# A change to a kernel

A Trainium2 kernel in Tile. Each change is traced through the code before it is run; then its result is given, and at the end why.

## The inputs

From the reference program:

~~~python
D_MODEL = 1024
BATCH = 1
SEQ = 256
DEPTH = 2
N_META = 16
MIX_WIDTH = D_MODEL
HEAD_DIM = 64
SB_WIDTH = MIX_WIDTH // 4
SB_HEADS = SB_WIDTH // HEAD_DIM
SB_BLOCK = 128
DN_WIDTH = MIX_WIDTH // 4
DN_HEADS = DN_WIDTH // HEAD_DIM
DN_CONV = 4
DN_CHUNK = 64
S5_WIDTH = MIX_WIDTH - SB_WIDTH - DN_WIDTH
S5_GROUP = 16
S5_GROUPS = S5_WIDTH // S5_GROUP
S5_STATE = 64
D_FF = ((8 * D_MODEL // 3 + 127) // 128) * 128
IN_SPLITS = (SB_WIDTH, SB_WIDTH, SB_WIDTH, 3 * DN_WIDTH, DN_WIDTH, DN_HEADS, DN_HEADS, S5_WIDTH)
IN_WIDTH = sum(IN_SPLITS)
EPS = 1e-6
kernel_name = 'hymba_sb_deltanet_s5_macaron'
_first_inputs = setup_inputs
_narrow_inputs = setup_inputs
~~~

The reference program's inputs, by name, type and shape:

~~~text
x: float32 [1, 256, 1024]
meta_tokens: float32 [16, 1024]
ffn1_norm: float32 [2, 1024]
ffn1_w_gate: float32 [2, 1024, 2816]
ffn1_w_up: float32 [2, 1024, 2816]
ffn1_w_down: float32 [2, 2816, 1024]
mix_norm: float32 [2, 1024]
w_in: float32 [2, 1024, 2312]
sb_out_norm: float32 [2, 64]
dn_conv_w: float32 [2, 4, 768]
dn_a_log: float32 [2, 4]
dn_dt_bias: float32 [2, 4]
dn_out_norm: float32 [2, 64]
s5_a_re: float32 [2, 32, 64]
s5_a_im: float32 [2, 32, 64]
s5_log_dt: float32 [2, 32]
s5_b_re: float32 [2, 32, 64, 16]
s5_b_im: float32 [2, 32, 64, 16]
s5_c_re: float32 [2, 32, 16, 64]
s5_c_im: float32 [2, 32, 16, 64]
s5_d: float32 [2, 512]
s5_w_glu: float32 [2, 512, 512]
s5_b_glu: float32 [2, 512]
s5_out_norm: float32 [2, 512]
w_out: float32 [2, 1024, 1024]
ffn2_norm: float32 [2, 1024]
ffn2_w_gate: float32 [2, 1024, 2816]
ffn2_w_up: float32 [2, 1024, 2816]
ffn2_w_down: float32 [2, 2816, 1024]
final_norm: float32 [1024]
~~~

## The kernel

This version passes the check below. Parts that the changes do not touch are left out, as marked.

~~~python
import math
from contextlib import ExitStack
from itertools import chain
import concourse.bass as bass
import concourse.tile as tile
from concourse import mybir
from concourse._compat import with_exitstack
F32 = mybir.dt.float32
F32R = mybir.dt.float32r
BF16 = mybir.dt.bfloat16
I32 = mybir.dt.int32
AF = mybir.ActivationFunctionType
ALU = mybir.AluOpType
AX = mybir.AxisListType
PSUM = bass.MemoryType.PSUM
P = 128
NMETA = 16
SEQ = 256
T = NMETA + SEQ
TP = 288
D = 1024
NB = D // P
F = 2816
NF = F // P
INW = 2312
DEPTH = 2
NQ = 16
NCH = T // 4
EPS = 1e-6
MAGIC = 12582912.0
TWO_PI = 6.283185
NEG = -1e30
TOK = ((0, 128), (128, 128), (256, 16))
SA, SB = 1, 1
MIX = "C2 C3 U0 g U1 g g U2 g g g U3 g Q0 p0 p1 Q1 t0 p2 p3 K0 i t1 K1 a a t2 C0 a a i C1 i t3 a a i C4 i a a i C5 l i " \
      "y0 V0 i y1 V1 i y2 Z0 y3 Z1 v r r r r x r r x r n a r r r r a m S4 S6 o S0 S2"
NBUF = (3, 2, 3)
LO_POOL = 5
SET_SILU = "silu_and_others"
SET_LNEXP = "natural_log_exp_and_others"
SET_GELU = "gelu_apprx_tanh_and_others"
def bc(ap, axis, n):
    return ap.unsqueeze(axis).to_broadcast([*ap.shape[:axis], n, *ap.shape[axis:]])
def f32(ap):
    return ap.bitcast(F32)
class Trunk:
    def __init__(self, ctx, tc, a, out):
        self.ctx, self.tc, self.nc, self.a, self.out = ctx, tc, tc.nc, a, out
        pool = lambda n, b, **k: ctx.enter_context(tc.tile_pool(name=n, bufs=b, **k))
# ... lines 50 to 59 left out
    def psum(self, tag, nm):
        return self.ps.tile([P, 512], F32, tag=tag, name=nm, bufs=2)
    def order(self, after, before):
        self.tc.add_manual_dep(
            after, before.name,
            mybir.DependencyInfo(mybir.DependencyClass.NoSync, mybir.DependencyReason.DATA),
            reason="activation tables",
        )
    def phase(self, name):
        if name == self.set:
            return
        self.set = name
        i = self.nc.scalar.preload_act_table_set(name)
        i = getattr(i, "ins", i)
        for p in self.since:
            self.order(i, p)
        if not self.since and self.load_ins is not None:
            self.order(i, self.load_ins)
        self.since = []
        self.load_ins = i
    def act(self, out, in_, func, **k):
        i = self.nc.scalar.activation(out, in_, func, **k)
        i = getattr(i, "ins", i)
        if self.load_ins is not None:
            self.order(i, self.load_ins)
        self.since.append(i)
    def rsqrt(self, out, x, **k):
        self.act(out, x, AF.Ln, **k)
        self.act(out, out, AF.Exp, scale=-0.5)
    def newton(self, r, x, t, n=1, bias=0.0):
        V = self.nc.vector
        V.scalar_tensor_tensor(t, x, n * bias, r, op0=ALU.add, op1=ALU.mult)
        V.scalar_tensor_tensor(t, t, -0.5 / n, r, op0=ALU.mult, op1=ALU.mult)
        i = V.scalar_tensor_tensor(r, t, 1.5, r, op0=ALU.add, op1=ALU.mult)
        self.last_root = getattr(i, "ins", i)
    def weights(self, src, kn, cols, tiles=None):
        nc = self.nc
        n = kn * cols
        view = lambda t: t[:, :n].rearrange("p (k f) -> p k f", k=kn)
        r = self.raw.tile([P, 1088], F32, tag="raw", name="raw")
        for s, c0, c1 in src if isinstance(src, list) else [(src, 0, cols)]:
            nc.sync.dma_start(view(r)[:, :, c0:c1], s.rearrange("(k p) f -> p k f", p=P))
        h, l = tiles or (self.wsp.tile([P, 1088], F32R, tag=f"w{i}", name=f"w{i}", bufs=NBUF["hl".index(i)]) for i in "hl")
        nc.scalar.activation(h[:, :n], r[:, :n], AF.Copy)
        nc.vector.tensor_tensor(l[:, :n], r[:, :n], f32(h[:, :n]), op=ALU.subtract)
        return view(h), view(l)
    def mm3(self, p, wh, wl, xh, xl, first, last):
        mm = self.nc.tensor.matmul
        mm(p, wh, xh, start=first, stop=False)
        mm(p, wh, xl, start=False, stop=False)
        mm(p, wl, xh, start=False, stop=last)
# ... lines 111 to 127 left out
    def project(self, *args):
        g = self.project_g(*args)
        while True:
            try:
                next(g)
            except StopIteration as e:
                return e.value
    def start(self):
        nc, c = self.nc, self.const
        V, G = nc.vector, nc.gpsimd
        with self.tc.tile_pool(name="mk", bufs=1) as t:
            J, I = (t.tile([P, P], I32, name=n) for n in ("mJ0", "mI0"))
            G.iota(J, [[0, P]], base=0, channel_multiplier=1)
            G.iota(I, [[1, P]], base=0, channel_multiplier=0)
            self.ident = c.tile([P, P], F32, name="ident")
            V.tensor_tensor(self.ident, J, I, op=ALU.is_equal)
            self.eps = c.tile([P, 1], F32, name="eps")
            G.memset(self.eps, EPS)
            self.ones = c.tile([P, P], F32, name="ones")
# ... lines 147 to 153 left out
    def masks(self, t):
        nc, c = self.nc, self.const
        V, G, PE = nc.vector, nc.gpsimd, nc.tensor
        mk = lambda nm, sh=[P, P], d=F32: c.tile(sh, d, name=nm)
        tmp = lambda nm, d=F32: t.tile([P, 4, P], d, tag=nm, name=f"mk{nm}")
        it = tmp("VB0", I32)
        J, I, Js, Is = (it[:, i] for i in range(4))
        ft, gt = tmp("VB1"), tmp("CT")
        G.iota(J, [[0, P]], base=0, channel_multiplier=1)
        G.iota(I, [[1, P]], base=0, channel_multiplier=0)
# ... lines 164 to 166 left out
        V.tensor_tensor(self.triI, J, I, op=ALU.is_le)
        V.tensor_tensor(self.sl, J, I, op=ALU.is_gt)
        V.tensor_tensor(self.nsufI, J, I, op=ALU.is_ge)
        V.tensor_scalar(self.nsufI, self.nsufI, -1.0, None, op0=ALU.mult)
        su = ft[:, 0]
        V.tensor_tensor(su, J, I, op=ALU.is_lt)
        EQ = {3: mk("bd3"), 4: ft[:, 1], 5: ft[:, 2], 6: mk("bd6")}
# ... lines 174 to 193 left out
        V.tensor_tensor(self.triBD, self.triI, EQ[5], op=ALU.mult)
        V.tensor_tensor(self.slBD, self.sl, EQ[5], op=ALU.mult)
        yield
        self.negl = mk("negl", [P, P], BF16)
        V.tensor_scalar(self.negl, self.sl, NEG, None, op0=ALU.mult)
# ... lines 199 to 202 left out
        self.TTf = mk("TTf", [P, 8, P])
# ... lines 204 to 210 left out
        G.iota(ii, [[1, NCH]], base=0, channel_multiplier=0)
# ... lines 212 to 216 left out
    def load_gain(self, t):
        g = t.tile([NB, P], F32, name="gain0")
        self.nc.scalar.dma_start(g, self.a["ffn1_norm"][0].rearrange("(b p) -> b p", p=P))
        p = self.psum("c", "pgain")
        self.nc.tensor.transpose(p[:, :NB], g, self.ident[:NB, :NB])
        self.gain1 = self.const.tile([P, NB], F32, name="gain1")
        self.nc.vector.tensor_copy(self.gain1, p[:, :NB])
    def load_params(self, prm):
        nc, a, c = self.nc, self.a, self.const
        q = nc.sync
        row = 0
        at = {}
        for nm, pat in (("ffn1_norm", "l (b p) -> (l b) p"), ("mix_norm", "l (b p) -> (l b) p"),
                        ("ffn2_norm", "l (b p) -> (l b) p"), ("s5_out_norm", "l (b p) -> (l b) p"),
                        ("s5_b_glu", "l (b p) -> (l b) p"), ("dn_conv_w", "l k (b p) -> (l k b) p")):
# ... lines 232 to 236 left out
        for nm in ("dn_out_norm", "sb_out_norm"):
# ... lines 238 to 241 left out
        self.prm = c.tile([P, row], F32, name="prm")
# ... lines 243 to 250 left out
        self.dng = g("dn_out_norm", pat="p (l b) -> p l b", l=DEPTH)
# ... lines 252 to 254 left out
    def finish_params(self, t, sel):
        nc, a, c = self.nc, self.a, self.const
        V, PE = nc.vector, nc.tensor
        r = t.tile([1, 2, DEPTH, 4], F32, name="rowp")
        q = t.tile([4, 2, DEPTH], F32, name="colp")
# ... lines 260 to 267 left out
        gp = c.tile([P, 2, DEPTH, 9], F32, name="gatep")
        pv = p[:, :16].rearrange("p (i l h) -> p i l h", i=2, l=DEPTH)
# ... lines 270 to 275 left out
    def load_x(self):
        nc = self.nc
        self.xT = self.res.tile([P, NB, T], F32, name="xT")
        self.xh = self.res.tile([P, NB, T], F32R, name="xh")
        self.xl = self.res.tile([P, NB, T], F32R, name="xl")
        with self.tc.tile_pool(name="xin", bufs=1, reuse_waits="tile") as xp:
            parts = (("meta_tokens", 0, 0, 16), ("x", 0, 16, 128), ("x", 128, 144, 128))
            ts = {}
            def load(h):
                for i, (src, s0, t0, n) in enumerate(parts):
                    t = xp.tile([P, 512], F32, name=f"xin{i}{h}")
                    s = self.a[src] if src == "meta_tokens" else self.a[src][0]
                    nc.sync.dma_start(t[:n, :], s[s0:s0 + n, 512 * h:512 * h + 512])
                    ts[h, i] = t, t0, n
# ... lines 290 to 299 left out
    def norm_begin(self, name, l):
        self.gt = self.gain[name][:, l]
        self.acc = None
    def split(self, x, b, t0=0):
        g, h = self.gt[:, b:b + 1], self.xh[:, b, t0:]
        self.nc.scalar.activation(h, x, AF.Copy, scale=g)
        self.nc.vector.scalar_tensor_tensor(self.xl[:, b, t0:], x, g, f32(h), op0=ALU.mult, op1=ALU.subtract)
    def square(self, b, late, t0=0, pool=None):
        nc = self.nc
        sq = (pool or self.small).tile([P, T], F32, tag="sq", name="sq", bufs=4 if pool else 2)
        nc.scalar.activation(sq[:, t0:], self.xT[:, b, t0:], AF.Square)
        if self.acc is None:
            self.acc = sq
        else:
            acc = self.small.tile([P, T], F32, tag="acc", name="acc", bufs=2)
            e = nc.vector if late else nc.gpsimd
            e.tensor_tensor(acc[:, t0:], self.acc[:, t0:], sq[:, t0:], op=ALU.add)
            self.acc = acc
    def norm_block(self, b, late, t0=0):
        with self.tc.high_priority(0):
            self.split(self.xT[:, b, t0:], b, t0)
            self.square(b, late, t0)
    def rms(self, acc, n, t0, out, tag="c"):
        PE = self.nc.tensor
        p = self.psum(tag, "pms")
        PE.matmul(p[:, t0:T], self.ones, acc[:, t0:T], start=True, stop=True)
        self.rsqrt(out[:, t0:], p[:, t0:T], scale=1.0 / n, bias=self.eps)
        t = self.small.tile([P, T], F32, tag="nt", name="nt", bufs=1)
        self.newton(out[:, t0:], p[:, t0:T], t[:, t0:], n, EPS)
    def norm_end(self, t0=0):
        if self.acc is None:
            return
        self.R = self.small.tile([P, T], F32, tag="R", name="R", bufs=1)
        with self.tc.high_priority(0):
            self.phase(SET_LNEXP)
            self.rms(self.acc, D, t0, self.R)
            self.acc = None
            self.phase(SET_SILU)
    def ffn(self, which, l, nxt):
        nc, a = self.nc, self.a
        V, G, PE = nc.vector, nc.gpsimd, nc.tensor
# ... lines 341 to 343 left out
        N = T - t0
        self.norm_end(t0)
        R = self.R[:, t0:]
        with ExitStack() as es:
            hp = es.enter_context(self.tc.tile_pool(name="ffn", bufs=1, reuse_waits="tile"))
            hh = hp.tile([P, NF, T], F32R, name="hh")
            hl = hp.tile([P, NF, T], F32R, name="hl")
# ... lines 351 to 355 left out
            for c in range(F // 256):
# ... lines 357 to 359 left out
                for j in range(2):
                    f = c * 2 + j
                    g1 = hp.tile([P, T], F32, tag="g1", name="g1", bufs=2)[:, :N]
# ... lines 363 to 365 left out
                    h = hp.tile([P, T], F32, tag="h", name="h", bufs=2)[:, :N]
# ... lines 367 to 398 left out
    def tokens_out(self, tmp):
        nc = self.nc
        self.gfin = tmp.tile([P, D], F32, name="gfin")
        nc.sync.dma_start(self.gfin, self.a["final_norm"].unsqueeze(0).to_broadcast([P, D]))
        self.xtok = [tmp.tile([P, D], F32, name=f"xtok{i}") for i in range(2)]
        yield
        for half in range(2):
# ... lines 406 to 413 left out
    def down_last(self, wd, hh, hl, tmp):
        nc = self.nc
        V, G, A, PE = nc.vector, nc.gpsimd, nc.scalar, nc.tensor
        self.phase(SET_LNEXP)
        pd = [[self.psum(t, "pd") for _ in range(2)] for t in "ab"]
        def products(f, h, lo, i, es=(0, 1)):
            ts = slice(i * P, i * P + P)
            for e in es:
                for w, x in ((h, hh), (h, hl), (lo, hh)):
                    PE.matmul(pd[i][e], x[:, f, ts], w[:, 0, e * 512:e * 512 + 512],
                              start=f == 0 and w is h and x is hh, stop=f == NF - 1 and w is lo)
# ... lines 425 to 437 left out
        for i in range(2):
            ss = tmp.tile([P, 2], F32, tag="ss", name="ss", bufs=2)
            R, R2, t = (tmp.tile([P, 1], F32, tag=f"f{n}", name=f"f{n}", bufs=2) for n in "rRt")
            x = self.xtok[i]
            for e in range(2):
                es = slice(e * 512, e * 512 + 512)
                V.scalar_tensor_tensor(x[:, es], pd[i][e], 0.5, x[:, es], op0=ALU.mult, op1=ALU.add)
                j = tmp.tile([P, 512], F32, tag="junk", name="junk", bufs=1)
# ... lines 446 to 462 left out
    def exp_acc(self, o, x, shape, nm, pool):
        V = self.nc.vector
        t = lambda n, d=F32: pool.tile(shape, d, tag=f"ea{nm}{n}", name=f"ea{n}", bufs=1)
# ... lines 466 to 468 left out
        V.tensor_scalar(k, k, MAGIC, None, op0=ALU.subtract)
# ... lines 470 to 476 left out
        V.tensor_scalar(k, k, 127.0, 8388608.0, op0=ALU.add, op1=ALU.mult)
        V.tensor_copy(ki, k)
        V.tensor_tensor(o, pl, ki.bitcast(F32), op=ALU.mult)
    def s5_alloc(self):
        c, G = self.const, self.nc.gpsimd
        self.W1 = [c.tile([P, NQ, P], F32, name=f"W1{i}") for i in range(2)]
        self.W2 = [c.tile([P, NQ, 4, 2, 16], F32, name=f"W2{i}") for i in range(2)]
        self.M0 = c.tile([P, NQ, P], F32, name="M0")
        for t in self.W2:
            G.memset(t, 0.0)
        self.cs = c.tile([P, NQ, NCH], F32, name="cs")
        self.sn = c.tile([P, NQ, NCH], F32, name="sn")
        self.dec = c.tile([P, NQ, NCH], F32, name="dec")
        self.quarter = c.tile([P, 1], F32, name="quarter")
        G.memset(self.quarter, 1.5707964)
    def s5_tables(self, l, tmp):
        nc, a = self.nc, self.a
        V, G, PE = nc.vector, nc.gpsimd, nc.tensor
        G.memset(self.M0, 0.0)
        def small(nm):
            return tmp.tile([P, NQ], F32, tag=f"s_{nm}", name=nm, bufs=1)
        def tt(o, x, y, op, e=V):
            e.tensor_tensor(o, x, y, op=op)
            return o
        def frac(o, src, t):
            V.tensor_scalar(t, src, MAGIC, MAGIC, op0=ALU.add, op1=ALU.subtract)
            tt(o, src, t, ALU.subtract)
            V.tensor_scalar(o, o, 0.5, -0.5, op0=ALU.min, op1=ALU.max)
            return o
        pin = tmp.tile([NQ, 3, P], F32, tag="scr", name="pin", bufs=2)
        nc.sync.dma_start(pin[:, 0, :], a["s5_a_re"][l].rearrange("(q g) p -> q (g p)", g=2))
        nc.sync.dma_start(pin[:, 1, :], a["s5_a_im"][l].rearrange("(q g) p -> q (g p)", g=2))
        ld = tmp.tile([NQ, 2], F32, name="ld")
# ... lines 510 to 515 left out
        prm = tmp.tile([P, 3, NQ], F32, name="prm")
# ... lines 517 to 524 left out
        V.tensor_scalar(q4, r, 0.25, None, op0=ALU.add)
# ... lines 526 to 532 left out
        V.tensor_scalar(ex, ex, 1.0, None, op0=ALU.subtract)
# ... lines 534 to 541 left out
        mk = tmp.tile([P, NQ], I32, name="mk")
# ... lines 543 to 545 left out
        V.tensor_scalar(e1, em, 1.0, None, op0=ALU.add)
# ... lines 547 to 549 left out
        pw = tmp.tile([P, 2, 5, NQ], F32, name="pw")
# ... lines 551 to 584 left out
        V.tensor_scalar(q4, r, 4.0, None, op0=ALU.mult)
        frac(r4, q4, t)
        V.tensor_scalar(byrow(r4h), pairs(r4), 6144.0, 6144.0, op0=ALU.add, op1=ALU.subtract)
        tt(byrow(r4l), pairs(r4), byrow(r4h), ALU.subtract)
        scratch = lambda nm, sh: tmp.tile(sh, F32, tag="scr", name=nm, bufs=2)
        br = tmp.tile([P, NQ, 16], F32, tag="Ck0", name="br")
        bi = tmp.tile([P, NQ, 16], F32, tag="Ck1", name="bi")
# ... lines 592 to 594 left out
        def whole(o, src, x, shift=0.0):
            V.tensor_scalar(x, src, shift, MAGIC, op0=ALU.add, op1=ALU.add)
            V.scalar_tensor_tensor(o, x, MAGIC, src, op0=ALU.subtract, op1=ALU.subtract)
# ... lines 598 to 613 left out
        Bb = tmp.tile([P, 2, NQ, 16], F32, name="Bb")
# ... lines 615 to 623 left out
        CT = tmp.tile([P, 2, NQ, 16], F32, tag="CT", name="CT")
# ... lines 625 to 635 left out
        half = [slice(64 * g, 64 * g + 64) for g in range(2)]
        power = lambda o, qs, k0, n: bc(pw[:, o, k0:k0 + n, qs].rearrange("p k q -> p q k"), 3, 16)
        every = slice(0, NQ)
        nai = tmp.tile([P, 5, NQ], F32, name="nai")
# ... lines 640 to 655 left out
        dd = tmp.tile([32, NQ], F32, name="dd")
        with nc.allow_non_contiguous_dma(reason="small parameters"):
            nc.sync.dma_start(dd, a["s5_d"][l].rearrange("(q r) -> r q", r=32))
        VB = [tmp.tile([P, 8, 4, 2, 16], F32, tag=f"VB{o}", name=f"VB{o}") for o in range(2)]
        Ck = [tmp.tile([P, 8, 4, 16], F32, tag=f"Ck{o}", name=f"Ck{o}") for o in range(2)]
        for o in range(2):
            G.memset(VB[o], 0.0)
        for b in range(2):
# ... lines 664 to 683 left out
            for h in range(2):
# ... lines 685 to 690 left out
                Dd = tmp.tile([32, 4, 32], F32, name="Dd", bufs=1)
                V.tensor_tensor(Dd, bc(self.ident[:32, :32], 1, 4), bc(dd[:, hs], 2, 32), op=ALU.mult)
                R0 = tmp.tile([32, 4, P], F32, tag="scr", name="R0", bufs=2)
# ... lines 694 to 702 left out
    def s5_tile(self, nm):
        return self.tmp.tile([P, 2, 4, NCH], F32, tag="s5w", name=nm, bufs=2)
    def s5_inputs(self, u, r):
        tmp, A, PE = self.tmp, self.nc.scalar, self.nc.tensor
        if r == 0:
            self.U = tmp.tile([P, 4, 4, NCH], F32, name="s5U")
            self.S = [tmp.tile([P, 2, 4, NCH], F32, name=f"s5z{i}") for i in range(4)]
            for k in range(4):
                for j in range(4):
                    o = self.U[32 * (3 - j):32 * (3 - j) + 32, k]
                    i = u[32 * k:32 * k + 32, :, j * NCH:j * NCH + NCH]
                    (self.nc.vector.tensor_copy if j % 2 else A.copy)(o, i)
        for o in range(2):
            p = self.psum("b", "pinc")
            for b in range(4):
                PE.matmul(p[:, b * NCH:(b + 1) * NCH], self.W1[o][:, 4 * b + r, :], self.U[:, r, b, :], start=True, stop=True)
            A.copy(self.S[r][:, o], p[:, :T].rearrange("p (b c) -> p b c", b=4))
    def s5_states(self, r):
        V, G = self.nc.vector, self.nc.gpsimd
# ... lines 722 to 725 left out
        V.tensor_tensor(w, z, bc(cs, 1, 2), op=ALU.mult)
        V.tensor_tensor(x[:, 0], z[:, 1], sn, op=ALU.mult)
        V.scalar_tensor_tensor(flat(x[:, 1]), flat(z[:, 0]), -1.0, flat(sn), op0=ALU.mult, op1=ALU.mult)
        V.tensor_tensor(z, w, x, op=ALU.add)
# ... lines 730 to 732 left out
        V.tensor_tensor(w, z, bc(cs, 1, 2), op=ALU.mult)
        V.tensor_tensor(x, z, bc(sn, 1, 2), op=ALU.mult)
# ... lines 735 to 737 left out
    def s5_outputs(self, u, r):
        PE = self.nc.tensor
        p = self.psum("b", "pY")
        for b in range(4):
            q = 4 * b + r
            po = p[:, b * NCH:(b + 1) * NCH]
            PE.matmul(po, self.M0[:, q, :], self.U[:, r, b, :], start=True, stop=False)
            for k in range(2):
                PE.matmul(po, self.W2[k][:, q].rearrange("p k g c -> p (k g c)"), self.S[r][:, k, b], start=False, stop=k == 1)
        for t in range(4):
            o = u[32 * r:32 * r + 32, :, t * NCH:t * NCH + NCH]
            self.act(o, p[32 * t:32 * t + 32, :T].rearrange("p (b c) -> p b c", b=4), AF.Gelu_apprx_tanh)
    def dn_tile(self, sh, nm, b=1):
        return self.tmp.tile(sh, F32, tag="d_" + nm, name=nm, bufs=b)
    def c288(self, nm):
        return self.tmp.tile([P, TP], F32, tag="dc", name=nm, bufs=6)
    def cv(self, nm):
        return self.tmp.tile([P, TP], F32, tag="cv", name=nm, bufs=3)
    def m1024(self, nm):
        return self.tmp.tile([P, 1024], F32, tag="m", name=nm, bufs=1)
    @staticmethod
    def hsl(h):
        return slice(64 * (h % 2), 64 * (h % 2) + 64)
    def dn_products(self, rhs, t, tt, tag):
        V, PE = self.nc.vector, self.nc.tensor
        kn = self.kn
        for par in range(2):
# ... lines 765 to 776 left out
    def dn_gates(self, l, qkv, ba):
        nc, tmp = self.nc, self.tmp
        V, G, A, PE = nc.vector, nc.gpsimd, nc.scalar, nc.tensor
        psum = lambda nm: self.psum("d", nm)
# ... lines 781 to 803 left out
        V.scalar_tensor_tensor(g, x, 0.0, g, op0=ALU.max, op1=ALU.add)
        V.tensor_tensor(g, g, nea, op=ALU.mult)
        self.kn, kb = tl([P, 2, TP], "kn"), tl([P, 2, TP], "kb")
# ... lines 807 to 818 left out
        for par in range(2):
# ... lines 820 to 834 left out
        self.eg, self.egl, self.el = ex[:, 0:9], ex[:, 9:17], ex[:, 17:25]
        self.beg = tl([P, 9], "beg")
# ... lines 837 to 842 left out
        V.tensor_tensor(Et, Et, self.triIc, op=ALU.mult)
# ... lines 844 to 852 left out
        self.kb = kb.rearrange("p b t -> p (b t)")
        yield
    def dn_inverse(self):
        nc = self.nc
        V, G, A, PE = nc.vector, nc.gpsimd, nc.scalar, nc.tensor
        psum = lambda nm: self.psum("d", nm)
        tl, c288, LT, TTf = self.dn_tile, self.c288, self.LT, self.TTf
# ... lines 860 to 867 left out
        V.tensor_tensor(L8, L32, bc(self.m8c, 1, 9), op=ALU.mult)
# ... lines 869 to 894 left out
        for k in range(2):
# ... lines 896 to 899 left out
            X = t9("X32")
# ... lines 901 to 918 left out
        X = t8x32(0)
# ... lines 920 to 927 left out
        py = psum("py2")
# ... lines 929 to 934 left out
        for i, (s, e) in enumerate(pr):
            if i:
                V.tensor_scalar(TTf[s, :, e], py[s, :256].rearrange("p (u i) -> p u i", i=32), -1.0, None, op0=ALU.mult)
            else:
                A.activation(TTf[s, :, e], py[s, :256].rearrange("p (u i) -> p u i", i=32), AF.Copy, scale=-1.0)
        yield
        lo, hi = slice(0, 64), slice(64, 128)
        X = self.m1024("X128")[:, :512].rearrange("p (u i) -> p u i", i=64)
        px = psum("px3")
        for u in range(8):
            PE.matmul(px[hi, u * 32:u * 32 + 32], LT[lo, u, hi], T64[:, u, :], start=True, stop=True)
        A.copy(X[hi, :, 0:32], px[hi, :256].rearrange("p (u i) -> p u i", i=32))
        px = psum("px4")
        for u in range(8):
            PE.matmul(px[hi, u * 32:u * 32 + 32], LT[32:64, u, hi], T32[32:64, u, :], start=True, stop=True)
        V.tensor_copy(X[hi, :, 32:64], px[hi, :256].rearrange("p (u i) -> p u i", i=32))
        yield
        py = psum("py3")
        for u in range(8):
            PE.matmul(py[lo, u * 64:u * 64 + 64], X[hi, u, :], TTf[hi, u, hi], start=True, stop=True)
        pv = py.rearrange("p (u i) -> p u i", i=64)
        V.tensor_scalar(TTf[lo, 0:4, hi], pv[lo, 0:4], -1.0, None, op0=ALU.mult)
        A.activation(TTf[lo, 4:8, hi], pv[lo, 4:8], AF.Copy, scale=-1.0)
        yield
    def dn_rest(self, qkv):
        nc = self.nc
        V, G, A, PE = nc.vector, nc.gpsimd, nc.scalar, nc.tensor
        psum = lambda nm: self.psum("d", nm)
        tl, hsl, kn, TTf = self.dn_tile, self.hsl, self.kn, self.TTf
        bet, eg, egl, el, beg = self.bet, self.eg, self.egl, self.el, self.beg
        quad = [slice(32 * q, 32 * q + 32) for q in range(4)]
        unit = lambda c, h: 4 * (h % 2) + 2 * c + h // 2
        pn = self.psum("b", "pn")
        for b in range(2):
            sq = self.cv("sq")
            A.activation(sq, qkv[:, b, :], AF.Square)
            for c in range(2):
                PE.matmul(pn[:, 4 * c + 2 * b:4 * c + 2 * b + 2], sq[:, c * P:c * P + P], self.bd64[:, 0::64], start=True, stop=True)
            for x in range(2):
                PE.matmul(pn[quad[2 * b + x], 8:9], sq[:, 256:288], self.bd64[:, 64 * x:64 * x + 1], start=True, stop=True)
        self.eq = eq = tl([P, 9], "eq")
        V.tensor_scalar(eq, pn[:, 0:9], EPS, 64 * EPS, op0=ALU.add, op1=ALU.mult)
        qn = qkv[:, 0:2]
        yield
        AT, ATt = self.E, self.Et
        self.dn_products(qn, AT, ATt, "b")
        yield
        vb, kg = [], []
        for c in range(2):
            pv = self.psum("b", "pv")
            for b in range(2):
                PE.transpose(pv[:, b * P:b * P + P], qkv[:, 4 + b, c * P:c * P + P], self.ident)
                PE.transpose(pv[:, 256 + b * P:256 + b * P + P], kn[:, b, c * P:c * P + P], self.ident)
            v, k = tl([P, 4, 64], "vb", 2), tl([P, 4, 64], "kg", 2)
            pvv = pv.rearrange("p (h d) -> p h d", d=64)
            V.tensor_tensor(v, pvv[:, 0:4], bc(bet[:, 4 * c:4 * c + 4], 2, 64), op=ALU.mult)
            V.tensor_tensor(k, pvv[:, 4:8], bc(egl[:, 4 * c:4 * c + 4], 2, 64), op=ALU.mult)
            vb.append(v)
            kg.append(k)
        pv = self.psum("b", "pvt")
        for h in range(4):
            PE.matmul(pv[32 * h:32 * h + 32, 0:64], qkv[hsl(h), 4 + h // 2, 256:288], self.ident[hsl(h), hsl(h)], start=True, stop=True)
        vbt = tl([P, 64], "vbt")
        V.tensor_scalar(vbt, pv[:, 0:64], bet[:, 8:9], None, op0=ALU.mult)
        yield
        qf = qkv.rearrange("p b t -> p (b t)")
        self.o = o = qf[:, 576:1152].rearrange("p (u d) -> p u d", d=64)
        ds = tl([P, 512], "ds")
        v4 = lambda t: t.rearrange("p (h d) -> p h d", d=64)
        S = None
        for c in range(2):
            ts = slice(c * P, c * P + P)
            r = vb[c]
            if c:
                t = r = v4(ds[:, 0:256])
                for par in range(2):
                    pk = psum("pk")
                    hs = hsl(par)
                    for b in range(2):
                        PE.matmul(pk[:, b * 64:b * 64 + 64], kn[hs, b, ts], S[hs, b, :], start=True, stop=True)
                        PE.matmul(pk[:, 128 + b * 64:128 + b * 64 + 64], qn[hs, b, ts], S[hs, b, :], start=True, stop=True)
                    pkv = pk[:, :256].rearrange("p (x h d) -> p x h d", x=2, d=64)
                    s = slice(4 * c + par, 4 * c + 4, 2)
                    V.tensor_tensor(t[:, par::2], pkv[:, 0], bc(beg[:, s], 2, 64), op=ALU.mult)
                    V.tensor_tensor(o[:, s], pkv[:, 1], bc(eg[:, s], 2, 64), op=ALU.mult)
                V.tensor_tensor(r, vb[c], t, op=ALU.add)
                yield
            pv = psum("pvn")
            for h in range(4):
                PE.matmul(pv[:, h * 64:h * 64 + 64], TTf[:, unit(c, h), :], r[:, h, :], start=True, stop=True)
            v = v4(qf[:, 1152:1408] if c else ds[:, 256:512])
            A.copy(v.rearrange("p h d -> p (h d)"), pv[:, :256])
            yield
            pS = psum("pS")
            for h in range(4):
                PE.matmul(pS[hsl(h), (h // 2) * 64:(h // 2) * 64 + 64], kg[c][:, h, :], v[:, h, :], start=True, stop=True)
            for h in range(4):
                PE.matmul(pS[:, 256 + h * 64:256 + h * 64 + 64], AT[:, unit(c, h), :], v[:, h, :], start=True, stop=True)
            Sn = qf[:, 1408 + 128 * c:1536 + 128 * c].rearrange("p (b d) -> p b d", d=64)
            if c == 0:
                A.copy(Sn.rearrange("p b d -> p (b d)"), pS[:, :128])
                A.copy(o[:, 0:4].rearrange("p h d -> p (h d)"), pS[:, 256:])
            else:
                for h in range(4):
                    V.scalar_tensor_tensor(Sn[hsl(h), h // 2, :], S[hsl(h), h // 2, :], el[hsl(h), 4 + h:5 + h],
                                           pS[hsl(h), (h // 2) * 64:(h // 2) * 64 + 64], op0=ALU.mult, op1=ALU.add)
                V.tensor_tensor(o[:, 4:8], o[:, 4:8], pS[:, 256:].rearrange("p (h d) -> p h d", d=64), op=ALU.add)
            S = Sn
            yield
        pk = psum("pkt")
        for h in range(4):
            q = quad[h]
            PE.matmul(pk[q, 0:64], kn[hsl(h), h // 2, 256:288], S[hsl(h), h // 2, :], start=True, stop=True)
            PE.matmul(pk[q, 64:128], qn[hsl(h), h // 2, 256:288], S[hsl(h), h // 2, :], start=True, stop=True)
        r, v = tl([P, 64], "rt2"), tl([P, 64], "vnt")
        V.scalar_tensor_tensor(r, pk[:, 0:64], beg[:, 8:9], vbt, op0=ALU.mult, op1=ALU.add)
        V.tensor_scalar(o[:, 8], pk[:, 64:128], eg[:, 8:9], None, op0=ALU.mult)
        yield
        pv = psum("pvt2")
        for q in quad:
            PE.matmul(pv[q, 0:64], self.TTt[q, :], r[q, :], start=True, stop=True)
        A.copy(v, pv[:, 0:64])
        yield
        for q in quad:
            PE.matmul(pv[q, 64:128], ATt[q, :], v[q, :], start=True, stop=True)
        V.tensor_tensor(o[:, 8], o[:, 8], pv[:, 64:128], op=ALU.add)
        yield
    def dn_norm(self):
        V, A, o = self.nc.vector, self.nc.scalar, self.o
        sq = self.m1024("osq")[:, :576].rearrange("p (u d) -> p u d", d=64)
        A.activation(sq, o, AF.Square)
        R = self.dn_tile([P, 9], "oR")
        V.tensor_reduce(R, sq, axis=AX.X, op=ALU.add)
        V.scalar_tensor_tensor(R, R, 1.0 / 64, self.eq, op0=ALU.mult, op1=ALU.add)
        r, t = self.dn_tile([P, 9], "or"), self.dn_tile([P, 9], "ot")
        self.rsqrt(r, R)
        self.newton(r, R, t)
        V.tensor_tensor(o, o, bc(r, 2, 64), op=ALU.mult)
    def dn_out(self, zg, g, slot):
        nc = self.nc
        V, G, A, PE = nc.vector, nc.gpsimd, nc.scalar, nc.tensor
        o, hsl = self.o, self.hsl
        od = self.dn_tile([P, 2, 64], "od")
        G.tensor_copy(od, bc(o[:, 8], 1, 2))
        for b in range(2):
            po = self.psum("d", "po")
            for c in range(2):
                PE.transpose(po[:, c * P:c * P + P], o[:, 4 * c + 2 * b:4 * c + 2 * b + 2].rearrange("p h d -> p (h d)"), self.ident)
            PE.transpose(po[:, 256:256 + P], od.rearrange("p x d -> p (x d)"), self.ident)
            y = self.c288("dy")[:, :T]
            V.tensor_tensor(y[:, :256], po[:, :256], zg[:, b, :256], op=ALU.mult)
            for h in (2 * b, 2 * b + 1):
                V.tensor_tensor(y[hsl(h), 256:T], po[hsl(h), 256 + 32 * h:256 + 32 * h + 16], zg[hsl(h), b, 256:T], op=ALU.mult)
            A.activation(self.xh[:, slot + b, :], y, AF.Copy, scale=g)
            V.scalar_tensor_tensor(self.xl[:, slot + b, :], y, g, f32(self.xh[:, slot + b, :]), op0=ALU.mult, op1=ALU.subtract)
    def sb(self, l, q, k, v, slot):
        nc, tmp = self.nc, self.tmp
        V, G, A, PE = nc.vector, nc.gpsimd, nc.scalar, nc.tensor
        psum = lambda nm: self.psum("c", nm)
        flat = lambda t: t.rearrange("p q m -> p (q m)")
        wf, ef = flat(self.W1[0]), flat(self.W1[1])
        vt = [t.rearrange("p (h d) -> p h d", d=64) for t in (wf[:, 1728:1984], ef[:, 1728:1984], tmp.tile([P, 256], F32, name="vt"))]
        def values():
            for c, (t0, n) in enumerate(TOK):
                pv = psum("pvs")
                for b in range(2):
                    PE.transpose(pv[:n, b * P:b * P + P], v[:, b, t0:t0 + n], self.ident)
                A.copy(vt[c][:n], pv[:n, :256].rearrange("p (h d) -> p h d", d=64))
        self.sb_values = values
        W = [wf[:, h * 432:h * 432 + 432] for h in range(4)]
        Z = {}
        skip = dict(skip_group_check=True)
        def scores(h):
            hs, b = slice(64 * (h % 2), 64 * (h % 2) + 64), h // 2
            pz = psum("pz")
            PE.matmul(pz[:, 0:272], k[hs, b, 0:128], q[hs, b, 0:272], start=True, stop=False, **skip)
            PE.matmul(pz[:, 272:416], k[hs, b, 128:256], q[hs, b, 128:272], start=False, stop=True, **skip)
            for c0, n in ((0, P), (272, P), (416, 16)):
                PE.matmul(pz[:, c0:c0 + n], self.identb, self.negs[:, :n], start=False, stop=True, **skip)
            PE.matmul(pz[:16, 416:432], k[hs, b, 256:272], q[hs, b, 256:272], start=False, stop=True, **skip)
            e = ef[:, (h % 4) * 432:(h % 4) * 432 + 432]
            self.act(e, pz[:, :432], AF.Abs)
# ... lines 1117 to 1120 left out
        def weights(h):
            pz, e = Z[h]
            PE.matmul(pz[:, 0:432], self.nsufI, e, start=False, stop=False, **skip)
            PE.matmul(pz[:, 128:272], self.nones, e[:, 272:416], start=False, stop=False, **skip)
            PE.matmul(pz[:, 256:432].rearrange("p (x i) -> p x i", i=16)[:, 0::9], self.nones, bc(e[:, 416:432], 1, 2), start=False, stop=True, **skip)
            self.act(W[h], pz[:, :432], AF.Exp)
        def outputs(b):
            po = self.psum("d", "pob")
            for h in (2 * b, 2 * b + 1):
                p = po[64 * (h % 2):64 * (h % 2) + 64]
                PE.matmul(p[:, 0:272], vt[0][:, h, :], W[h][:, 0:272], start=True, stop=False)
                PE.matmul(p[:, 128:272], vt[1][:, h, :], W[h][:, 272:416], start=False, stop=False)
                PE.matmul(p[:, 256:272], vt[2][:16, h, :], W[h][:16, 416:432], start=False, stop=True)
            r, y = self.cv("sbr")[:, :T], self.cv("sby")[:, :T]
# ... lines 1135 to 1147 left out
    def glu(self, l, gy):
        nc = self.nc
        V, G, A = nc.vector, nc.gpsimd, nc.scalar
# ... lines 1151 to 1182 left out
        yield
    def unit(self, src, cols, tags="a"):
        ps = [self.psum(t, "proj") for t in tags]
        h, l = self.weights(src, NB, cols)
        for j, p in enumerate(ps):
            w = min(P, cols - j * P)
            for k in range(NB):
                self.mm3(p[:w, :T], h[:, k, j * P:j * P + w], l[:, k, j * P:j * P + w],
                         self.xh[:, k, :], self.xl[:, k, :], k == 0, k == NB - 1)
        return ps
    def mixer(self, l, nxt):
        nc, a = self.nc, self.a
        V, G, A, PE = nc.vector, nc.gpsimd, nc.scalar, nc.tensor
# ... lines 1196 to 1198 left out
        R = self.R
        with ExitStack() as es:
            self.tmp = tmp = es.enter_context(self.tc.tile_pool(name="mix", bufs=1, reuse_waits="tile"))
            qkv = tmp.tile([P, 6, TP], F32, name="qkv")
            G.memset(qkv[:, :, T:], 0.0)
            ba = tmp.tile([8, TP], F32, name="ba")
# ... lines 1205 to 1220 left out
            u = tmp.tile([P, 4, T], F32, name="s5u")
            zr = tmp.tile([P, 2, T], F32, name="pz")
            q, k, v = (tmp.tile([P, 2, T], F32, name=f"p{n}") for n in "qkv")
            def s5_in(b):
                p, = self.unit(w_in[:, 1800 + b * P:1800 + b * P + P], P, "ba"[b % 2])
                i = lambda t: t.rearrange("p (c j) -> p c j", j=4)
                V.tensor_tensor(u[:, b, :].rearrange("p (j c) -> p c j", j=4), i(p[:, :T]), i(R), op=ALU.mult)
            def proj(c0, dst, b):
                p, = self.unit(w_in[:, c0 + b * P:c0 + b * P + P], P)
                V.scalar_tensor_tensor(dst[:, b, :], p[:, :T], 0.125 if c0 == 0 else 1.0, R, op0=ALU.mult, op1=ALU.mult)
            def do_z(b):
                proj(1536, zr, b)
                t = self.cv("zt")[:, :T]
                self.act(t, zr[:, b, :], AF.Tanh, scale=0.5)
                V.scalar_tensor_tensor(zr[:, b, :], t, 1.0, zr[:, b, :], op0=ALU.add, op1=ALU.mult)
            def silu():
                self.phase(SET_SILU)
                for b in (0, 4):
                    self.act(qkv[:, b:b + 2, :T], qkv[:, b:b + 2, :T], AF.Silu)
                self.phase(SET_GELU)
            def norms():
                self.phase(SET_LNEXP)
            rows = dict(S=((4, 5, 6, 7),), Y=((0, 1), (2, 3)))
            def w_out_part(x, d0, tag):
                ks = rows[x]
                lo = min(k for g in ks for k in g)
                n = sum(len(g) for g in ks)
                ps = [self.psum(tag[i % len(tag)], "proj") for i in range(2)]
                h, w = self.weights(w_out[lo * P:(lo + n) * P, d0 * P:d0 * P + 256], n, 256)
                for g in ks:
                    for j in range(2):
                        js = slice(j * P, j * P + P)
                        for k in g:
                            self.mm3(ps[j][:, :T - t0], h[:, k - lo, js], w[:, k - lo, js],
                                     self.xh[:, k, t0:], self.xl[:, k, t0:], k == ks[0][0], k == ks[-1][-1])
                for j in range(2):
                    x_, p = self.xT[:, d0 + j, t0:], ps[j][:, :T - t0]
                    if x == "S":
                        y = self.cv("sy")[:, :T - t0]
                        V.tensor_tensor(y, p, self.R5[:, t0:], op=ALU.mult)
                        p = y
                    V.tensor_tensor(x_, p, x_, op=ALU.add)
            chains = dict(g=self.dn_gates(l, qkv, ba), i=self.dn_inverse(), r=self.dn_rest(qkv),
                          a=self.sb(l, q, k, v, 0), x=self.glu(l, u))
            steps = dict(C=conv, U=s5_in, Q=lambda b: proj(0, q, b), K=lambda b: proj(256, k, b), V=lambda b: proj(512, v, b),
                         Z=do_z, p=lambda r: self.s5_inputs(u, r), t=self.s5_states, y=lambda r: self.s5_outputs(u, r),
                         l=silu, v=lambda: self.sb_values(), n=norms, S=lambda d0: w_out_part("S", d0, "ab"[d0 // 2 % 2]),
                         o=lambda: (self.dn_norm(), self.dn_out(zr, self.dng[:, l], 2)),
                         m=lambda: self.rms(self.acc, 4 * 512, 0, self.R5, "b"))
            for x in MIX.split():
                if x in chains:
                    next(chains[x], None)
                else:
                    steps[x[0]](*(int(n) for n in x[1:]))
            assert all(next(c, 0) == 0 for c in chains.values())
# ... lines 1276 to 1281 left out
    def run(self):
        self.phase(SET_LNEXP)
        self.start()
        for l in range(DEPTH):
            last = l == DEPTH - 1
            self.ffn("ffn1", l, ("mix_norm", l))
            self.mixer(l, ("ffn2_norm", l))
            self.ffn("ffn2", l, None if last else ("ffn1_norm", l + 1))
_INS = ['x', 'meta_tokens', 'ffn1_norm', 'ffn1_w_gate', 'ffn1_w_up', 'ffn1_w_down', 'mix_norm', 'w_in',
        'sb_out_norm', 'dn_conv_w', 'dn_a_log', 'dn_dt_bias', 'dn_out_norm', 's5_a_re', 's5_a_im', 's5_log_dt',
        's5_b_re', 's5_b_im', 's5_c_re', 's5_c_im', 's5_d', 's5_w_glu', 's5_b_glu', 's5_out_norm', 'w_out',
        'ffn2_norm', 'ffn2_w_gate', 'ffn2_w_up', 'ffn2_w_down', 'final_norm']
_OUTS = [((1, SEQ, D), 'float32')]
@with_exitstack
def trunk_kernel(ctx: ExitStack, tc: tile.TileContext, args, out):
    Trunk(ctx, tc, args, out).run()
def kernel(**inputs):
# ... lines 1299 to 1302 left out
    from concourse.bass_utils import run_bass_kernel_spmd as _run
    nc = _bacc.Bacc("TRN2", target_bir_lowering=False, num_devices=1)
    arrays, args = {}, {}
    for name in _INS:
        a = _np.ascontiguousarray(inputs[name])
        arrays[f"in_{name}_dram"] = a
        args[name] = nc.dram_tensor(f"in_{name}_dram", a.shape, _mybir.dt.from_np(a.dtype), kind="ExternalInput").ap()
    shape, dtype = _OUTS[0]
    out = nc.dram_tensor("out_0_dram", shape, _mybir.dt.from_np(_np.dtype(dtype)), kind="ExternalOutput").ap()
# ... lines 1312 to 1316 left out
~~~

## The check

Each version is built for the chip and then run in the instruction-level simulator with its race detector on. The run must end, and the outputs must be finite and agree with the reference within bounds. A version can fail by a data race, a semaphore race, a deadlock, NaN or inf, wrong values, a read of memory that it has not written, or a refusal by the build. The simulator fills memory that was never written with NaN and refuses most reads of bytes that still belong to an earlier tile. Tile gives a tile its slot at its first write; tiles of one tag take their slots in the order in which the code first writes them, while other ready work may be reordered; a deadlock over slots is found when the kernel is built.

## Change 1, to the kernel above

~~~diff
--- before.py
+++ after.py
@@ -33,7 +33,7 @@
 TOK = ((0, 128), (128, 128), (256, 16))
 SA, SB = 1, 1
 MIX = "C2 C3 U0 g U1 g g U2 g g g U3 g Q0 p0 p1 Q1 t0 p2 p3 K0 i t1 K1 a a t2 C0 a a i C1 i t3 a a i C4 i a a i C5 l i " \
-      "y0 V0 i y1 V1 i y2 Z0 y3 Z1 v r r r r x r r x r n a r r r r a m S4 S6 o S0 S2"
+      "y0 V0 i y1 V1 i y2 Z0 y3 Z1 v r r r r x r x r n a r r r r a m S4 S6 o S0 S2"
 NBUF = (3, 2, 3)
 LO_POOL = 5
 SET_SILU = "silu_and_others"
@@ -991,39 +991,50 @@
             V.tensor_tensor(k, pvv[:, 4:8], bc(egl[:, 4 * c:4 * c + 4], 2, 64), op=ALU.mult)
             vb.append(v)
             kg.append(k)
+            if c:
+                kw = self.kb[:, :256].rearrange("p (h d) -> p h d", d=64)
+                V.tensor_tensor(kw, pvv[:, 4:8], bc(beg[:, 4:8], 2, 64), op=ALU.mult)
         pv = self.psum("b", "pvt")
         for h in range(4):
             PE.matmul(pv[32 * h:32 * h + 32, 0:64], qkv[hsl(h), 4 + h // 2, 256:288], self.ident[hsl(h), hsl(h)], start=True, stop=True)
         vbt = tl([P, 64], "vbt")
         V.tensor_scalar(vbt, pv[:, 0:64], bet[:, 8:9], None, op0=ALU.mult)
+        pw = self.psum("b", "pwt")
+        for h in range(4):
+            PE.matmul(pw[hsl(h), (h // 2) * P:(h // 2) * P + P], kw[:, h, :], TTf[:, unit(1, h), :], start=True, stop=True)
+        Wt = self.kb[:, 256:512].rearrange("p (b i) -> p b i", b=2)
+        A.copy(Wt.rearrange("p b i -> p (b i)"), pw[:, :256])
         yield
         qf = qkv.rearrange("p b t -> p (b t)")
         self.o = o = qf[:, 576:1152].rearrange("p (u d) -> p u d", d=64)
         ds = tl([P, 512], "ds")
+        skip = dict(skip_group_check=True)
         v4 = lambda t: t.rearrange("p (h d) -> p h d", d=64)
         S = None
         for c in range(2):
             ts = slice(c * P, c * P + P)
-            r = vb[c]
             if c:
-                t = r = v4(ds[:, 0:256])
+                for i, w in enumerate((Wt, qn[:, :, ts])):
+                    for par in range(2):
+                        hs = hsl(par)
+                        for b in range(2):
+                            PE.matmul(pv1[par][:, (2 * i + b) * 64:(2 * i + b) * 64 + 64], w[hs, b, :], S[hs, b, :], start=False, stop=b == 1, **skip)
+            else:
+                pv = psum("pvn")
+                for h in range(4):
+                    PE.matmul(pv[:, h * 64:h * 64 + 64], TTf[:, unit(c, h), :], vb[c][:, h, :], start=True, stop=True)
+            v = v4(qf[:, 1152:1408] if c else ds[:, 256:512])
+            if c:
+                half = lambda par, i: pv1[par][:, i * P:i * P + P].rearrange("p (b d) -> p b d", d=64)
+                A.copy(v[:, 0::2], half(0, 0))
+                V.tensor_copy(v[:, 1::2], half(1, 0))
                 for par in range(2):
-                    pk = psum("pk")
-                    hs = hsl(par)
-                    for b in range(2):
-                        PE.matmul(pk[:, b * 64:b * 64 + 64], kn[hs, b, ts], S[hs, b, :], start=True, stop=True)
-                        PE.matmul(pk[:, 128 + b * 64:128 + b * 64 + 64], qn[hs, b, ts], S[hs, b, :], start=True, stop=True)
-                    pkv = pk[:, :256].rearrange("p (x h d) -> p x h d", x=2, d=64)
-                    s = slice(4 * c + par, 4 * c + 4, 2)
-                    V.tensor_tensor(t[:, par::2], pkv[:, 0], bc(beg[:, s], 2, 64), op=ALU.mult)
-                    V.tensor_tensor(o[:, s], pkv[:, 1], bc(eg[:, s], 2, 64), op=ALU.mult)
-                V.tensor_tensor(r, vb[c], t, op=ALU.add)
-                yield
-            pv = psum("pvn")
-            for h in range(4):
-                PE.matmul(pv[:, h * 64:h * 64 + 64], TTf[:, unit(c, h), :], r[:, h, :], start=True, stop=True)
-            v = v4(qf[:, 1152:1408] if c else ds[:, 256:512])
-            A.copy(v.rearrange("p h d -> p (h d)"), pv[:, :256])
+                    V.tensor_tensor(o[:, 4 + par:8:2], half(par, 1), bc(eg[:, 4 + par:8:2], 2, 64), op=ALU.mult)
+                Sd = ds[:, 0:128].rearrange("p (b d) -> p b d", d=64)
+                for par in range(2):
+                    V.tensor_tensor(Sd[hsl(par)], S[hsl(par)], bc(el[hsl(par), 4 + par:8:2], 2, 64), op=ALU.mult)
+            else:
+                A.copy(v.rearrange("p h d -> p (h d)"), pv[:, :256])
             yield
             pS = psum("pS")
             for h in range(4):
@@ -1035,11 +1046,13 @@
                 A.copy(Sn.rearrange("p b d -> p (b d)"), pS[:, :128])
                 A.copy(o[:, 0:4].rearrange("p h d -> p (h d)"), pS[:, 256:])
             else:
-                for h in range(4):
-                    V.scalar_tensor_tensor(Sn[hsl(h), h // 2, :], S[hsl(h), h // 2, :], el[hsl(h), 4 + h:5 + h],
-                                           pS[hsl(h), (h // 2) * 64:(h // 2) * 64 + 64], op0=ALU.mult, op1=ALU.add)
+                V.tensor_tensor(Sn, Sd, pS[:, :128].rearrange("p (b d) -> p b d", d=64), op=ALU.add)
                 V.tensor_tensor(o[:, 4:8], o[:, 4:8], pS[:, 256:].rearrange("p (h d) -> p h d", d=64), op=ALU.add)
             S = Sn
+            if c == 0:
+                pv1 = [self.psum("c", "pvn1") for _ in range(2)]
+                for h in range(4):
+                    PE.matmul(pv1[h % 2][:, h // 2 * 64:h // 2 * 64 + 64], TTf[:, unit(1, h), :], vb[1][:, h, :], start=h < 2, stop=h > 1, **skip)
             yield
         pk = psum("pkt")
         for h in range(4):
@@ -1049,6 +1062,7 @@
         r, v = tl([P, 64], "rt2"), tl([P, 64], "vnt")
         V.scalar_tensor_tensor(r, pk[:, 0:64], beg[:, 8:9], vbt, op0=ALU.mult, op1=ALU.add)
         V.tensor_scalar(o[:, 8], pk[:, 64:128], eg[:, 8:9], None, op0=ALU.mult)
+        self.dn_norm(0, 8)
         yield
         pv = psum("pvt2")
         for q in quad:
@@ -1059,23 +1073,31 @@
             PE.matmul(pv[q, 64:128], ATt[q, :], v[q, :], start=True, stop=True)
         V.tensor_tensor(o[:, 8], o[:, 8], pv[:, 64:128], op=ALU.add)
         yield
-    def dn_norm(self):
+    def dn_norm(self, lo, hi):
         V, A, o = self.nc.vector, self.nc.scalar, self.o
-        sq = self.m1024("osq")[:, :576].rearrange("p (u d) -> p u d", d=64)
-        A.activation(sq, o, AF.Square)
-        R = self.dn_tile([P, 9], "oR")
-        V.tensor_reduce(R, sq, axis=AX.X, op=ALU.add)
-        V.scalar_tensor_tensor(R, R, 1.0 / 64, self.eq, op0=ALU.mult, op1=ALU.add)
-        r, t = self.dn_tile([P, 9], "or"), self.dn_tile([P, 9], "ot")
+        n = hi - lo
+        if lo == 0:
+            self.osq = self.m1024("osq")[:, :576].rearrange("p (u d) -> p u d", d=64)
+            self.oR, self.rr, self.ot = (self.dn_tile([P, 9], nm) for nm in ("oR", "or", "ot"))
+        sq, (R, r, t) = self.osq, (x[:, lo:hi] for x in (self.oR, self.rr, self.ot))
+        if n == 1:
+            A.activation(sq[:, lo], o[:, lo], AF.Square, accum_out=R)
+        else:
+            A.activation(sq[:, lo:hi], o[:, lo:hi], AF.Square)
+            V.tensor_reduce(R, sq[:, lo:hi], axis=AX.X, op=ALU.add)
+        V.scalar_tensor_tensor(R, R, 1.0 / 64, self.eq[:, lo:hi], op0=ALU.mult, op1=ALU.add)
         self.rsqrt(r, R)
         self.newton(r, R, t)
-        V.tensor_tensor(o, o, bc(r, 2, 64), op=ALU.mult)
+        if n == 1:
+            self.od = self.dn_tile([P, 2, 64], "od")
+            V.tensor_scalar(self.od, bc(o[:, 8], 1, 2), r, None, op0=ALU.mult)
+        else:
+            V.tensor_tensor(o[:, lo:hi], o[:, lo:hi], bc(r, 2, 64), op=ALU.mult)
     def dn_out(self, zg, g, slot):
         nc = self.nc
         V, G, A, PE = nc.vector, nc.gpsimd, nc.scalar, nc.tensor
         o, hsl = self.o, self.hsl
-        od = self.dn_tile([P, 2, 64], "od")
-        G.tensor_copy(od, bc(o[:, 8], 1, 2))
+        od = self.od
         for b in range(2):
             po = self.psum("d", "po")
             for c in range(2):
@@ -1265,7 +1287,7 @@
             steps = dict(C=conv, U=s5_in, Q=lambda b: proj(0, q, b), K=lambda b: proj(256, k, b), V=lambda b: proj(512, v, b),
                          Z=do_z, p=lambda r: self.s5_inputs(u, r), t=self.s5_states, y=lambda r: self.s5_outputs(u, r),
                          l=silu, v=lambda: self.sb_values(), n=norms, S=lambda d0: w_out_part("S", d0, "ab"[d0 // 2 % 2]),
-                         o=lambda: (self.dn_norm(), self.dn_out(zr, self.dng[:, l], 2)),
+                         o=lambda: (self.dn_norm(8, 9), self.dn_out(zr, self.dng[:, l], 2)),
                          m=lambda: self.rms(self.acc, 4 * 512, 0, self.R5, "b"))
             for x in MIX.split():
                 if x in chains:
~~~

### Trace

1. Hunks in order.
- MIX: one `r` removed between the two `x`.
- c loop: new `kw` in `self.kb[:, :256]`, from `pvv[:, 4:8]` and `beg[:, 4:8]`.
- New PSUM tile `pw` (tag b), copied to `Wt` in `self.kb[:, 256:512]`.
- c=1 branch: `pk` (tag d), `t`, `r` and one yield removed; accumulation into `pv1[par]`; new `Sd` in `ds[:, 0:128]`.
- `Sn` update becomes one add; `pv1` takes two tiles of tag c at the end of c=0.
- `dn_norm(0, 8)` is called after `pkt`.
- `dn_norm` takes a range, keeps `osq` (tag m), `oR`, `or`, `ot`, uses `accum_out`, writes `od`.
- `dn_out` drops the GpSimd copy; step `o` calls `dn_norm(8, 9)`.

2. Do yields and MIX agree? Old: 11 yields (eq, products, vbt, two for c=0, three for c=1, three for the tail) and 4+2+1+4 = 11 `r`. New: 10 yields and 4+1+1+4 = 10 `r`. The final assert holds. Order: r3 builds `Wt`, r4 is v of c=0, `x`, r5 is S of c=0 plus `pv1`, `x`, r6 is c=1 v, `n`, `a`, r7 is S of c=1, r8 is `pkt` plus `dn_norm(0, 8)`, r9, r10.

3. Is the algebra the same? Old: v[i,d] = Σj TTf[j,i]·(vb[j,d] + beg[j]·Σk kn[k,j]·S[k,d]). New: kw[j,k] = kn[k,j]·beg[j], and `matmul(pw[hsl(h), ...], kw[:, h, :], TTf[:, unit(1, h), :])` gives Wt[k,i] = Σj kw[j,k]·TTf[j,i]. Then `w[hs, b, :]` against `S[hs, b, :]` gives Σk Wt[k,i]·S[k,d], the second term. Head index: the transpose puts block b at column 256+128b, so `pvv` index 4+2b+par is head h = 2b+par, and `beg[:, 4+h]` matches the old slice `4+par:8:2`. h=0 lands at partitions 0:64, columns 0:128; h=1 at 64:128, 0:128; h=3 at 64:128, 128:256. All of `pw[:, :256]` is written before the copy.

4. Do the written-bits of `pv1` give the intended sums? The Trainium skill, PSUM — Partial Sum Buffer, states that a first matmul clears the bits of the whole bank on its quadrants, and that a later matmul without that flag overwrites where the bit is clear and adds where it is set. For `pv1[0]`: h=0 has start=True, columns 0:64, all 128 partitions, so the bank's bits clear. h=2 has start=False, columns 64:128, bits clear, so it overwrites. `pv1[1]` does the same with h=1 and h=3. At r6, i=0 writes columns 0:64 and 64:128, bits set, and adds. i=1 writes columns 128:192 and 192:256, bits clear, and overwrites with q·S. Only one start per bank occurs, and the columns of the groups are disjoint. Every one of these matmuls carries `**skip`.

5. Row tiles in one bank? par=0 (rows 0:64) writes only `pv1[0]`, par=1 (rows 64:128) only `pv1[1]`; two live tiles hold different banks. The seeding matmuls use all 128 rows, and the Trainium skill, TensorE: Matmul & The Clock Gate, states that matmuls start and end in program order. `pw` uses K=128 throughout, with column tiles at 0 and 64. `A.copy` and `V.tensor_tensor` both read `pv1[0]`; Tile serialises two engines on one bank within a tile, which closes that collision.

6. Readers of `pv1`. `half(0, 0)` is columns 0:128, b=0,1, heads 0 and 2, into `v[:, 0::2]`; `half(1, 0)` gives heads 1 and 3. `half(par, 1)` times `eg[:, 4+par:8:2]` fills `o[:, 4+par:8:2]`: units 4, 6 and 5, 7. No column above 256 is read.

7. `Sd`. `Sd[hsl(par), b] = S[hsl(par), b]·el[hsl(par), 4+par+2b]`, the old factor `el[.., 4+h]`. Both SBUF inputs start at partition 64·par. Both halves are written before `Sn = Sd + pS[:, :128]`, which has one PSUM input. `ds[:, 0:128]` is free of v of c=0 at 256:512. `S` is `qf[1408:1536]`, written by `A.copy(Sn...)` at r5; v of c=1 at 1152:1408 stops short of it.

8. Slots. Tag b, two slots: `pv` c=0, `pv` c=1, `pvt`, `pwt`. `pvt` follows the readers of `pv` c=0; `pwt` follows the readers of `pv` c=1, among them the `kw` multiply, which needs no new tag b tile. Tag c: the three `pvs` tiles of step `v` are released by their copies before r5. `pv1` holds both slots from r5 to r6, and its readers depend on `S`, `Wt`, `eg` only, so a later tag c tile waits without forming a cycle. The PSUM tags of `glu` are left out. PSUM and SBUF do not grow; the removed `pk` block held no waits beyond Tile's data edges.

9. Is `self.kb` free? It has 576 columns, 512 are used. `kw` is written at r3 before `pw` reads it, `Wt` before r6. No `i` follows the first `r` in MIX, so `dn_inverse` and `TTf` are complete in code order. Whether a view still read later, such as `self.TTt`, lives in `kb` is decided in left-out lines of `dn_inverse` and `dn_products`.

10. `dn_norm(0, 8)` at r8. `o[:, 0:4]` is final at r5 and `o[:, 4:8]` at r7. The remaining tail touches only `o[:, 8]`. Step `n` precedes r8, so `rsqrt` is ordered after the load of `SET_LNEXP`. Tag m has one slot: could `osq` wait on a tile that r10 still reads? `Et` is written in `dn_gates` before `X128` takes the m slot and is read after it, so it cannot be an m tile. `osq` is released by the Square of step `o`, which needs only r10.

11. `dn_norm(8, 9)`. `R`, `r`, `t` are the [P,1] columns 8 of tiles made at lo=0. `accum_out=R` is the first write of `oR[:, 8]`, and the next line reads it; the Trainium skill, ScalarE activation tables: per-element evaluation and per-set limits, describes the sum as formed in the engine's accumulator, not in the destination. `rsqrt` writes `r` before `newton`, which writes `t` first. `eq[:, 8]` is at least 64·EPS², so the logarithm is finite on padded rows. `od` equals `o[:, 8]·r` twice, the value the old copy held; `r` is a legal per-partition scalar. `dn_out` reads `o[:, 0:8]` and `od` only.

12. Weighing. No printed line yields a fault: counts, indices, bits and slots close. The riskiest new access is the accumulation with start=False into `pv1`, closed by `start=h < 2` on the first matmul of each bank. Open points lie in unseen lines: other uses of `self.kb` and the tags of `glu`. The reordering of sums in fp32 should stay within bounds. The version is expected to pass.

Verdict before the run: it passes the check (chance of passing: 80 in 100).

### Result

The version passed the check. It also gave the right result on a Trainium2 chip.

## Why change 1 passed

A near version failed with a data race:

~~~text
PsumBankConflict: PSUM bank conflict (core 0): PE WRITE(pvn1_4530) and the earlier PE WRITE(pvn1_4530) both use PSUM bank 1, partitions 0-31, and nothing orders them: the earlier instruction is PE instruction #2629 and engine PE is only synchronized with PE instructions through #2603. PSUM collision: two Tensor Engine matmuls from different row tiles (stationary operands at SBUF partitions 0 and 64, tiling mode 64x128) write the same PSUM bank quadrant (partitions 0-127 and 0-127) without ordering. The PE array runs different row tiles of one tiling mode concurrently; on trn2 this is NRT error 1004 (PSUM_COLLISION) at 4 or more fp32 columns per matmul and silently wrong sums at 1-2 columns.
[cut]
~~~

From that version to this one:

~~~diff
--- before.py
+++ after.py
@@ -1015,7 +1015,9 @@
             ts = slice(c * P, c * P + P)
             if c:
-                pv = pv1
-                for h in range(4):
-                    PE.matmul(pv[:, h * 64:h * 64 + 64], Wt[hsl(h), h // 2, :], S[hsl(h), h // 2, :], start=False, stop=h == 3, **skip)
+                for i, w in enumerate((Wt, qn[:, :, ts])):
+                    for par in range(2):
+                        hs = hsl(par)
+                        for b in range(2):
+                            PE.matmul(pv1[par][:, (2 * i + b) * 64:(2 * i + b) * 64 + 64], w[hs, b, :], S[hs, b, :], start=False, stop=b == 1, **skip)
             else:
                 pv = psum("pvn")
@@ -1023,13 +1025,15 @@
                     PE.matmul(pv[:, h * 64:h * 64 + 64], TTf[:, unit(c, h), :], vb[c][:, h, :], start=True, stop=True)
             v = v4(qf[:, 1152:1408] if c else ds[:, 256:512])
-            A.copy(v.rearrange("p h d -> p (h d)"), pv[:, :256])
             if c:
-                pk = psum("pk")
-                for h in range(4):
-                    PE.matmul(pk[:, h * 64:h * 64 + 64], qn[hsl(h), h // 2, ts], S[hsl(h), h // 2, :], start=True, stop=True)
-                V.tensor_tensor(o[:, 4:8], pk[:, :256].rearrange("p (h d) -> p h d", d=64), bc(eg[:, 4:8], 2, 64), op=ALU.mult)
+                half = lambda par, i: pv1[par][:, i * P:i * P + P].rearrange("p (b d) -> p b d", d=64)
+                A.copy(v[:, 0::2], half(0, 0))
+                V.tensor_copy(v[:, 1::2], half(1, 0))
+                for par in range(2):
+                    V.tensor_tensor(o[:, 4 + par:8:2], half(par, 1), bc(eg[:, 4 + par:8:2], 2, 64), op=ALU.mult)
                 Sd = ds[:, 0:128].rearrange("p (b d) -> p b d", d=64)
                 for par in range(2):
                     V.tensor_tensor(Sd[hsl(par)], S[hsl(par)], bc(el[hsl(par), 4 + par:8:2], 2, 64), op=ALU.mult)
+            else:
+                A.copy(v.rearrange("p h d -> p (h d)"), pv[:, :256])
             yield
             pS = psum("pS")
@@ -1047,7 +1051,7 @@
             S = Sn
             if c == 0:
-                pv1 = self.psum("c", "pvn1")
+                pv1 = [self.psum("c", "pvn1") for _ in range(2)]
                 for h in range(4):
-                    PE.matmul(pv1[:, h * 64:h * 64 + 64], TTf[:, unit(1, h), :], vb[1][:, h, :], start=h == 0, stop=False, **skip)
+                    PE.matmul(pv1[h % 2][:, h // 2 * 64:h // 2 * 64 + 64], TTf[:, unit(1, h), :], vb[1][:, h, :], start=h < 2, stop=h > 1, **skip)
             yield
         pk = psum("pkt")
~~~

The riskiest place is the c=1 branch of `dn_rest`, where matmuls with 64-row stationary operands, `w[hs, b, :]` against `S[hs, b, :]`, write all 128 partitions of a PSUM tile. With `hs = hsl(par)` the operands start at partition 0 or 64, which are two row tiles. The message states that the PE array runs different row tiles of one tiling mode concurrently, so two of them that write one bank quadrant without ordering collide.

The near version had one tile, `pv1 = self.psum("c", "pvn1")`, and looped `Wt[hsl(h), h // 2, :]` over h = 0..3, so partitions 0 and 64 alternated into one bank. That matches the message: tile `pvn1_4530`, operands at partitions 0 and 64, tiling mode 64x128. The pair, #2629 and a later one, is an even and an odd head of that loop, whose matmuls are the only ones into that tile with 64-row stationary operands. Its single `pk` had the same pattern; the printed part of the message does not name it.

This version closes it with `pv1 = [self.psum("c", "pvn1") for _ in range(2)]` and the destination `pv1[par]`: each row tile has its own live tile, hence its own bank, for both the `Wt` and the `qn` products. `start=h < 2` gives each bank one clearing matmul, so columns 0:128 accumulate and 128:256 overwrite. The chip run gave the right result.

The trace in hindsight. Step 5 decided it: par=0 writes `pv1[0]` and par=1 writes `pv1[1]`, the separation that the near version lacked. Step 4 closed the second risk, the written-bits under `start=False`. The "only" in step 8 is wrong: the readers of `pv1` also depend on `qn`, `TTf` and `vb[1]` through its matmuls. Step 8 also left the tag c tiles `pz` of `sb` out of its count. Steps 8 and 9 rested on left-out lines, the PSUM tags of `glu` and other uses of `self.kb`; step 10 inferred the tag of `Et` without its allocation being printed. The build settles the slot doubts of steps 8 and 10, since no deadlock was found. The right values in the simulator and on the chip settle the reuse of `self.kb` and the first write through `accum_out=R` for the inputs checked.

To carry over. When a change merges per-head matmuls whose stationary operands start at different partitions (0 and 64 here) into shared PSUM tiles, list for each bank which row tiles write which quadrants, and check that no two row tiles of one tiling mode write the same bank quadrant without ordering. Then, where several accumulation groups are open together in one bank quadrant, recount that it gets exactly one start before the accumulating matmuls, or (trn2 only) a VectorE memset of the region to 0 first and no start on any matmul.
